# A change to a kernel

A Trainium2 kernel in raw Bass. Each change is traced through the code before it is run; then its result is given, and at the end why.

## The inputs

From the reference program:

~~~python
D_MODEL = 2048
BATCH = 1
SEQ = 512
DEPTH = 1
DEC_BATCH = 8
DEC_SEQ = 1
PAST_LEN = 2048
PAGE_SIZE = 128
MIX_WIDTH = D_MODEL
ATTN_WIDTH = MIX_WIDTH // 2
N_ATTN_HEADS = 8
DV = ATTN_WIDTH // N_ATTN_HEADS
DK = DV // 2
D_INNER = MIX_WIDTH - ATTN_WIDTH
SSM_HEADDIM = 64
N_SSM_HEADS = D_INNER // SSM_HEADDIM
N_GROUPS = 2
HEADS_PER_GROUP = N_SSM_HEADS // N_GROUPS
D_STATE = 128
CONV_W = 4
CONV_DIM = D_INNER + 2 * N_GROUPS * D_STATE
CHUNK = 128
Q_BLOCK = 128
D_FF = 4 * D_MODEL
PLE_DIM = 256
D_PROJ = 3 * ATTN_WIDTH + D_INNER + CONV_DIM + N_SSM_HEADS
NORM_EPS = 1e-6
SUBLN_EPS = 1e-5
kernel_name = "hymba_diffattn_ssd_step"
~~~

The reference program's inputs, by name, type and shape:

~~~text
x_prompt: float32 [1, 512, 2048]
x_sample: float32 [8, 1, 2048]
p_prompt: float32 [1, 1, 512, 256]
p_sample: float32 [1, 8, 1, 256]
cache_k: float32 [1, 160, 128, 8, 128]
cache_v: float32 [1, 160, 128, 8, 128]
page_table: int32 [8, 16]
state_ssm: float32 [1, 8, 16, 64, 128]
state_conv: float32 [1, 8, 3, 1536]
g_mix: float32 [1, 2048]
w_in: float32 [1, 2048, 5648]
lambda_q1: float32 [1, 64]
lambda_k1: float32 [1, 64]
lambda_q2: float32 [1, 64]
lambda_k2: float32 [1, 64]
w_subln: float32 [1, 128]
conv_w: float32 [1, 4, 1536]
conv_b: float32 [1, 1536]
dt_bias: float32 [1, 16]
a_log: float32 [1, 16]
d_skip: float32 [1, 16]
w_ssm_norm: float32 [1, 1024]
w_out: float32 [1, 2048, 2048]
g_ffn: float32 [1, 2048]
w_up: float32 [1, 2048, 8192]
w_down: float32 [1, 8192, 2048]
w_ple: float32 [1, 256, 2048]
w_ple_norm: float32 [1, 2048]
w_ple_gate: float32 [1, 2048, 2048]
g_final: float32 [2048]
~~~

## The kernel

This version passes the check below. Parts that the changes do not touch are left out, as marked.

~~~python
from contextlib import ExitStack
import concourse.bass as bass
from concourse import mybir
F32 = mybir.dt.float32
F32R = mybir.dt.float32r
I32 = mybir.dt.int32
ALU = mybir.AluOpType
ACT = mybir.ActivationFunctionType
AX = mybir.AxisListType.X
P = 128
D_MODEL = 2048
KT = D_MODEL // P
SEQ = 512
NB = 8
T = SEQ + NB
# ... lines 16 to 18 left out
PAGES = PAST // P
POOL = NB * PAGES + NB * PAGES // 4
AW = 1024
# ... lines 22 to 29 left out
CONV_DIM = 1536
CW = 4
CT = CONV_DIM // P
D_PROJ = 3 * AW + 1024 + CONV_DIM + NSH
# ... lines 34 to 43 left out
TZ = 16
TY = 8
JOBS = CT + 8
# ... lines 47 to 58 left out
def at(c, k, i):
    return c if i is None else i * k + c
class Chain:
    def __init__(self, eng, sem):
        self.eng, self.sem, self.n = eng, sem, 0
# ... lines 64 to 67 left out
def build(nc, d, d_out):
    ctx = ExitStack()
    with ctx:
        base = (nc.sbuf_base + 31) // 32 * 32
        sizes = [("RAW", 8192), ("WH", 8192), ("WL", 8192), ("UH", 33280), ("UL", 33280),
                 ("PJ", PT * T * 4), ("XX", 37504), ("CC", 9216)]
# ... lines 74 to 77 left out
        def sb(name, shape, dt, where, delta=0):
            return nc.alloc_sbuf_tensor_at(name, [P] + shape, dt, offset=off[where] + delta)[:]
        raw = sb("raw", [2, 1024], F32, "RAW")
# ... lines 81 to 84 left out
        pj = sb("pj", [PT, T], F32, "PJ")
# ... lines 86 to 99 left out
        gcol = const("gcol", [G_CB + CT])
        cwcol = const("cwcol", [CW * CT])
        cst = const("cst", [CT, NB * 3])
        dtt = const("dtt", [T])
        lamc = const("lamc", [4, DK])
        lams = const("lams", [8])
        epsc = const("epsc", [2])
        ssx = const("ssx", [8])
        hcol = const("hcol", [4])
        rowm = const("rowm", [NB])
        nmx = const("nmx", [3, 2])
        sums = const("sums", [3, 2])
        ptab = const("ptab", [NB * PAGES], I32)
        rsum = const("rsum", [3, 2])
        halfs = const("halfs", [2])
        xt = sb("xt", [QB, D_MODEL], F32, "PJ")
        xs = sb("xs", [D_MODEL], F32, "PJ", 32768)
        junk = sb("junk", [D_MODEL], F32, "XX")
        junk2 = sb("junk2", [D_MODEL], F32, "XX", 25088)
        rdiag = sb("rdiag", [QB, P], F32, "XX", 8192)
        grow = sb("grow", [P], F32, "XX", 16384)
        cwrow = sb("cwrow", [P], F32, "XX", 16896)
        cstrow = sb("cstrow", [CONV_DIM], F32, "XX", 17408)
        kpage = sb("kpage", [4, AW], F32, "XX")
        sc = sb("sc", [NB, PAGES + 1, 16], F32, "XX", 16384)
        qbc = sb("qbc", [2, AW], F32, "XX", 25088)
# ... lines 126 to 132 stand in the diff
        vtok = sb("vtok", [QB, AW], F32, "UH", 16384)
        kstok = sb("kstok", [AW], F32, "UH", 36864)
        vstok = sb("vstok", [AW], F32, "UH", 40960)
        xbtok = sb("xbtok", [CONV_DIM], F32, "UH", 45056)
        dist = sb("dist", [896], F32, "UH", 51200)
        alibi = sb("alibi", [896], F32, "UH", 54784)
        wd = sb("wd", [NB, PAGES + 1, NH], F32, "UH", 58368)
        dbias = sb("dbias", [PAGES, 16], F32, "XX", 25088)
        dmx = sb("dmx", [P], F32, "XX", 26112)
        ddiag = sb("ddiag", [P], F32, "XX", 26624)
        drc = sb("drc", [P], F32, "XX", 27136)
        ddist = sb("ddist", [PAGES], F32, "XX", 27648)
        dm1 = sb("dm1", [1], F32, "XX", 27712)
        qk = sb("qk", [NH, NB], F32, "XX", 33280)
        sn = sb("sn", [16], F32, "XX", 37440)
        bcc = sb("bcc", [2, NB, NS], F32, "UH", 16384)
        acsh = sb("acsh", [SEQ], F32R, "UH", 28672)
        acsl = sb("acsl", [SEQ], F32R, "UH", 30720)
        bcj = sb("bcj", [NS], F32, "UH", 24576)
        stt = sb("stt", [2, NB, NS], F32, "XX", 16384)
        bx = sb("bx", [NB, NS], F32, "XX", 24576)
        tmp = sb("tmp", [2, T], F32, "XX", 28672)
        acs = sb("acs", [SEQ], F32, "XX", 32832)
# ... lines 156 to 160 left out
            t = sb(name, shape, F32, "XX", mpos[0])
# ... lines 162 to 183 left out
        xd = sb("xd", [QB, AW], F32, "UH", 32768)
        xdd = sb("xdd", [QB, AW], F32, "XX")
        sall = sb("sall", [QB, AW], F32, "UH")
# ... lines 187 to 195 left out
        oacc = sb("oacc", [AW], F32, "WL", 4096)
# ... lines 197 to 201 left out
        cs4 = sb("cs4", [CT, NB, 3], F32, "UH", 43168)
        csr = sb("csr", [CT, NB], F32, "UH", 44320)
        hT = pj[:, 0:KT, :]
        eT = pj[:, KT:2 * KT, :]
        xt3 = sb("xt3", [QB, D_MODEL], F32, "PJ", KT * T * 4)
        xs3 = sb("xs3", [D_MODEL], F32, "PJ", 2 * KT * T * 4)
        yt = sb("yt", [QB, D_MODEL], F32, "PJ", KT * T * 4)
        ys = sb("ys", [D_MODEL], F32, "PJ", 2 * KT * T * 4)
        hh = sb("hh", [2, 4, T], F32R, "PJ", KT * T * 4)
        hl = sb("hl", [2, 4, T], F32R, "PJ", (KT + 8) * T * 4)
# ... lines 212 to 220 left out
        q_scr = nc.dram_tensor("q_scr", (NB, AW), F32, kind="Internal").ap()
# ... lines 222 to 225 left out
        def sem(name):
            names[name] = ctx.enter_context(nc.semaphore(name))
            return names[name]
        raw_landed = [sem("raw_landed0"), sem("raw_landed1")]
        hi_ready, lo_ready, w_used = sem("hi_ready"), sem("lo_ready"), sem("w_used")
        group_free = sem("group_free")
        dve_step, act_step, pool_step = sem("dve_step"), sem("act_step"), sem("pool_step")
        s_x = sem("x_landed")
        s_xs, s_small, s_rest = sem("xs_landed"), sem("gains_landed"), sem("small_rest_landed")
        s_const, s_gt, s_gc = sem("consts_ready"), sem("gain_turned"), sem("gain_copied")
        s_sq, s_ss, s_rt = sem("squares_of_vector"), sem("squares_summed"), sem("rstd_by_token")
        s_rb, s_rd = sem("rstd_spread"), sem("rstd_copied")
        s_xT, s_uh, s_ul = sem("x_turned"), sem("u_hi"), sem("u_lo")
        s_xsT, s_us = sem("xs_turned"), sem("us_done")
        s_qt, s_qtc, s_qscr, s_qbc = sem("q_turned"), sem("q_rows"), sem("q_stored"), sem("q_spread")
        s_pt = sem("page_table_landed")
        s_kp = [sem(f"k_landed{i}") for i in range(4)]
        s_km, s_kr = sem("k_multiplied"), sem("k_reduced")
        s_zst, s_zout = sem("z_staged"), sem("z_stored")
        s_kt, s_vt, s_kto, s_vto = sem("k_turned"), sem("v_turned"), sem("k_rows"), sem("v_rows")
        s_rt3 = sem("rows_turned")
        s_kso, s_vso = sem("ks_rows"), sem("vs_xb_rows")
        s_out = sem("outputs_stored")
        s_kst_out = sem("k_prompt_stored")
# ... lines 250 to 256 stand in the diff
        s_lam, s_lame = sem("lam_products"), sem("lam_exp")
        a_s, a_b, a_nm, a_e = sem("scores"), sem("biased"), sem("neg_max"), sem("exp_done")
        a_rs, a_e1, a_w, a_t = sem("inv_sum"), sem("second_scaled"), sem("weights"), sem("w_turned")
        a_wt, a_o, a_oc = sem("w_turned_copied"), sem("attn_out"), sem("attn_out_copied")
        n_q, n_s, n_rt, n_o = sem("head_sq"), sem("head_sum"), sem("head_root"), sem("head_normed")
        c_dv, c_de = sem("conv_dec_sum"), sem("conv_dec_sigmoid")
        c_i, c_v, c_e, c_m = sem("conv_first"), sem("conv_sum"), sem("sigmoid_ready"), sem("conv_act")
        d_v, d_s = sem("dt_vector_steps"), sem("dt_scalar_steps")
        e_t, e_c, e_dx = sem("turned_steps"), sem("copied_steps"), sem("decay_exp_states")
        e_xt, e_xd, e_xdd = sem("x_rows_turned"), sem("x_rows"), sem("x_rows_decayed")
        e_bc, e_cb, e_cbc = sem("b_rows"), sem("cb_product"), sem("cb_copied")
        e_st, e_sm, e_sc = sem("states"), sem("state_decayed"), sem("state_ready")
        f_a, f_d, f_e, f_c = sem("acs_spread"), sem("seg"), sem("seg_exp"), sem("acs_exp")
        f_m, f_cm, f_y, f_yc = sem("mask_product"), sem("c_decayed"), sem("y_product"), sem("y_ready")
        f_cv = sem("c_decayed_odd")
        f_ft, f_fc = sem("final_turned"), sem("final_copied")
        g_bc, g_bs, g_bb = sem("bc_rows"), sem("bc_stored"), sem("bc_spread")
        g_xd = sem("x_dt")
        g_in = [sem("st_landed0"), sem("st_landed1")]
        g_c, g_r = sem("st_times_c"), sem("st_reduced")
        g_bd = sem("b_dot_c")
        u_in, u_n, u_out = sem("b_st_reloaded"), sem("st_new"), sem("st_stored")
        gated_at = lambda t: t + 1 if t < 4 else t + 2
# ... lines 280 to 286 stand in the diff
        h_pl = sem("p_lo")
        h_e, h_q, h_a = sem("h_ready"), sem("sq_ready"), sem("sq_added")
        h_s, h_rt = sem("norm_sum"), sem("norm_root")
        m_t, m_q, m_l = sem("relu_scaled"), sem("hidden_hi"), sem("hidden_lo")
        p_e, p_q = sem("e_ready"), sem("first_half_squared")
        x_i, x_m = sem("e_rstd_ready"), sem("e_scaled")
        x_e, x_r, x_h = sem("gate_sigmoid"), sem("gate_times_e"), sem("h_final")
        y_g, y_s, y_t, y_c = sem("gfin_landed"), sem("y_rstd"), sem("y_turned"), sem("y_copied_act")
        y_p, y_d = sem("y_gained_pool"), sem("y_copied_dve")
        Y_BANKS = (4, 5, 6, 7, 1, 2, 3)
        def y_quarter(u):
            q, r_ = u // 4, u % 4
            n = P if q < QB else NB
            dst = yt[:, q] if q < QB else ys[0:NB]
            c0, c1 = r_ * 512, (r_ + 1) * 512
            return ps[0:n, Y_BANKS[u % 7], :], dst[:, c0:c1], ssx[0:n, q:q + 1], gfin[0:n, c0:c1]
        y_out = sem("y_stored")
        block = ctx.enter_context(nc.Block())
        UN = NH * QB
        def wcols(w, row, col, rows=512, cols=256):
            return w[bass.ds(row, rows), bass.ds(col, cols)].rearrange("(k p) n -> p k n", p=P)
        w_in, w_out, w_up, w_down = d["w_in"][0], d["w_out"][0], d["w_up"][0], d["w_down"][0]
        w_ple, w_gate = d["w_ple"][0], d["w_ple_gate"][0]
# ... lines 310 to 318 left out
        def _(sp):
# ... lines 320 to 322 left out
            def load(src, c, per=0, i=None, elems=1024, k=4):
                sp.wait_ge(lo_ready, at(c + 1, per, i))
                dst = raw[:, c % 2, 0:elems].rearrange("p (k n) -> p k n", k=k)
                sp.dma_start(dst, src).then_inc(raw_landed[c % 2], 16)
            def load_in(c, i=None, per=8):
                g, k = c // 4, c % 4
                load(wcols(w_in, 512 * k, at(256 * g, 64 * per, i)), c, per, i)
            def pages(c, i):
                for pg in range(2 * c, 2 * c + 2):
                    idx = sp.value_load(ptab[0:1, bass.ds(at(pg, 32, i), 1)], min_val=0, max_val=POOL - 1)
                    sp.wait_ge(s_kr, at(pg + 1, 32, i))
                    sp.dma_start(kpage[:, pg % 4, :], d["cache_k"][0][bass.ds(idx, 1)]
                                 .rearrange("o t h d -> (o t) (h d)")).then_inc(s_kp[pg % 4], 16)
            def spread_q(b, i):
                if b:
                    sp.wait_ge(s_km, at(16 * (b - 1) + 1, 32, i))
                sp.dma_start(qbc[:, b % 2], q_scr[bass.ds(at(b, 2, i), 1), :].to_broadcast([P, AW]))\
                    .then_inc(s_qbc, 16)
            sp.dma_start(ptab[0:1, :], d["page_table"].rearrange("b g -> (b g)").unsqueeze(0)).then_inc(s_pt, 16)
# ... lines 342 to 344 left out
            with sp.Fori(0, 2) as i:
                for j in range(8):
                    load_in(4 + j, i)
            sp.wait_ge(s_qscr, 16)
            spread_q(0, None)
            pages(0, None)
            with sp.Fori(0, 3) as i:
                for j in range(16):
                    if j % 8 == 4:
                        spread_q(j // 8 + 1, i)
                    pages(j + 1, i)
                    load_in(20 + j, i, 16)
            for j in range(48, 64):
                if j == 52:
                    spread_q(7, None)
                if j < 63:
                    pages(j + 1, None)
                load_in(20 + j)
            for c in range(84, SL_DT):
                load_in(c)
            for c in range(2):
                sp.wait_ge(lo_ready, SL_DT + c + 1)
                sp.dma_start(raw[:, c % 2, :].rearrange("p (k n) -> p k n", k=8)[:, :, 0:NSH],
                             wcols(w_in, 1024 * c, D_PROJ - NSH, 1024, NSH)).then_inc(raw_landed[c % 2], 16)
# ... lines 369 to 393 stand in the diff
            sp.dma_start(d_out["k_sample"][0, :, 0].rearrange("b h d -> b (h d)"), kstok[0:NB, :])\
                .then_inc(s_out, 16)
            sp.wait_ge(s_vso, 1)
            sp.dma_start(d_out["v_sample"][0, :, 0].rearrange("b h d -> b (h d)"), vstok[0:NB, :])\
                .then_inc(s_out, 16)
            sp.wait_ge(s_vso, 3)
# ... lines 400 to 419 stand in the diff
            sp.dma_start(d_out["ssm_prompt"][0, 0].rearrange("(t h) p n -> (h p) t n", h=2), fst)\
                .then_inc(s_out, 16)
            for t in range(6):
                sp.wait_ge(g_c, t + 1)
                sp.dma_start(stt[:, t % 2], src[(t + 2) * P:(t + 3) * P]).then_inc(g_in[t % 2], 16)
            sp.wait_ge(g_r, 8)
            sp.dma_start(ptok, d["p_prompt"][0, 0].rearrange("(q p) n -> p q n", p=P)).then_inc(h_p, 16)
            sp.dma_start(pstok[0:NB, :], d["p_sample"][0, :, 0]).then_inc(h_p, 16)
            sp.wait_ge(z_s, 2)
            sp.wait_ge(f_yc, 8)
            sp.wait_ge(z_q, dec_squared_at[1])
            for q in range(QB):
                sp.dma_start(xt3[:, q, :], d["x_prompt"][0, q * P:(q + 1) * P, :]).then_inc(h_x, 16)
            sp.dma_start(xs3[0:NB, :], d["x_sample"][:, 0, :]).then_inc(h_x, 16)
            with sp.Fori(0, 7) as i:
                for j in range(4):
                    load_out(SL_OUT + 4 + j, i)
            def load_up(n, chunk, per_c, per_n, i):
                for j in range(8):
                    g, k = j // 4, j % 4
                    load(wcols(w_up, 512 * k, at(512 * chunk + 256 * g, 512 * per_c, i)), n + j, per_n, i)
            def load_down(n, chunk, per_c, per_n, i):
                for j in range(8):
                    load(wcols(w_down, at(512 * chunk, 512 * per_c, i), 256 * j), n + j, per_n, i)
# ... lines 444 to 455 left out
            with sp.Fori(0, 8) as i:
                for j in range(4):
                    load(wcols(w_gate, 512 * j, at(0, 256, i)), SL_GATE + j, 4, i)
# ... lines 459 to 472 left out
        def _(act):
            A = act.activation
            chain = Chain(act, act_step)
            act.sem_inc(s_zout, 16)
# ... lines 477 to 482 left out
            act.dma_start(grow[G_CB:G_CB + CT], vec("conv_b")).then_inc(s_small, 16)
            act.dma_start(cwrow[0:CW * CT], d["conv_w"][0].rearrange("j (t p) -> (j t) p", p=P))\
# ... lines 485 to 492 left out
            def hi(c, per=0, i=None, elems=1024):
                act.wait_ge(raw_landed[c % 2], at(16 * (c // 2 + 1), 8 * per, i))
                act.wait_ge(w_used, at(c + 1, per, i))
# ... lines 496 to 521 left out
            for c in range(4, 90):
# ... lines 523 to 532 left out
                if c in (53, 57, 61, 65):
                    m = (c - 53) // 4
                    act.wait_ge(s_zst, m + 1)
                    act.dma_start(z_scr[2 * m:2 * m + 2].rearrange("t p n -> p t n"), zst).then_inc(s_zout, 16)
# ... lines 537 to 577 left out
            def a_tap(j):
# ... lines 579 to 583 left out
                A(yb[:, j % 4, 0:SEQ], pj[:, TX + j, 0:SEQ], ACT.Identity,
                  bias=gcol[:, G_CB + j:G_CB + j + 1],
                  scale=cwcol[:, 3 * CT + j:3 * CT + j + 1]).then_inc(c_i, 1)
            def a_sigmoid(j):
                if j >= 4:
                    act.wait_ge(c_m, j - 3)
                if j < CT:
                    if j == 0:
                        act.wait_ge(s_nv, 1)
                        act.wait_ge(s_out, 16 * 6)
                    act.wait_ge(c_v, j + 1)
                    A(eb[:, j % 4, 0:SEQ], yb[:, j % 4, 0:SEQ], ACT.Sigmoid).then_inc(c_e, 1)
                else:
                    if j == CT:
                        act.wait_ge(z_in, 16)
                    A(eb[:, j % 4], pj[:, TZ + j - CT, :], ACT.Sigmoid).then_inc(c_e, 1)
# ... lines 600 to 602 left out
            for s in range(UN + 7):
# ... lines 604 to 615 left out
                if 8 <= s < UN + 4 and s % QB == 2:
                    head_root(s // QB - 2)
                if s == 7:
                    act.wait_ge(d_v, 1)
                    A(sp5[1][0:NSH], sp5[1][0:NSH], ACT.Exp, scale=-1.0).then_inc(d_s, 1)
                    A(hcol[0:NSH, 2:3], hcol[0:NSH, 1:2], ACT.Exp).then_inc(d_s, 1)
                if s == 9:
                    act.wait_ge(d_v, 2)
                    A(sp5[3][0:NSH], sp5[2][0:NSH], ACT.Ln).then_inc(d_s, 1)
                if s == 31:
                    act.wait_ge(e_t, 3)
                    act.wait_ge(s_dor, 2)
                    A(decb, ps[:, 7, 256:320].rearrange("p (h c) -> p h c", c=QB), ACT.Exp).then_inc(e_dx, 1)
                if s == 32:
                    act.wait_ge(e_c, 4)
                    A(dsk, dsk, ACT.Exp).then_inc(e_dx, 1)
                if s == 37:
                    for g in range(2):
                        act.wait_ge(e_t, g + 4)
                        A(btok[:, :, g, :], ps[:, 6 + g, :].rearrange("p (c n) -> p c n", c=QB), ACT.Copy)\
                            .then_inc(e_bc, 1)
                if s == 15:
                    act.wait_ge(d_v, 3)
# ... lines 639 to 647 stand in the diff
            act.wait_ge(e_t, 6)
            A(bcrow[0:NB], ps[0:NB, 6, :].rearrange("p (k n) -> p k n", k=4), ACT.Copy).then_inc(g_bc, 1)
            act.wait_ge(g_bc, 1)
            act.dma_start(bc_scr, bcrow[0:NB]).then_inc(g_bs, 16)
            act.wait_ge(s_dor, 2)
            A(hq8.rearrange("p (h b) -> p h b", b=NB), pj[:, TQ:TQ + NH, SEQ:T], ACT.Square)\
                .then_inc(n_q, 1)
# ... lines 655 to 661 stand in the diff
                act.dma_start(bcc[:, k], bc_scr[:, 2 + k].unsqueeze(0).to_broadcast([P, NB, NS]))\
                    .then_inc(g_bb, 16)
            act.wait_ge(g_bd, 2)
            act.dma_start(bd_scr, bcr[0:NB]).then_inc(g_bs, 16)
            act.wait_ge(g_bs, 32)
            act.dma_start(bcd, bd_scr.unsqueeze(0).to_broadcast([P, NB, 2])).then_inc(g_bb, 16)
            act.wait_ge(f_ft, 1)
            A(fst, ps[:, 0:2, :].rearrange("p b (t n) -> p (b t) n", n=NS), ACT.Copy).then_inc(f_fc, 1)
            def gated_square(t):
                act.wait_ge(z_y, gated_at(t))
                A(pj[:, TZ + t, 0:SEQ], pj[:, TY + t, 0:SEQ], ACT.Square).then_inc(z_q, 1)
            def dec_square(g):
                act.wait_ge(z_y, dec_gated_at[g])
                A(pj[:, TZ + 4 * g:TZ + 4 * g + 4, SEQ:T], pj[:, TY + 4 * g:TY + 4 * g + 4, SEQ:T],
                  ACT.Square).then_inc(z_q, 1)
            def gated_root(g):
                act.wait_ge(z_s, g + 1)
                A(halves(tmp[:, g]), ps[:, 2 * g:2 * g + 2, 0:HALF], ACT.Sqrt, bias=epsc[:, 0:1],
                  scale=1.0 / 512).then_inc(z_rt, 1)
            for h in range(NSH):
                act.wait_ge(f_a, h + 1)
                act.wait_ge(f_d, h + 1)
# ... lines 684 to 711 left out
            def square(c, per, i):
                act.wait_ge(h_e, at(c + 1, per, i))
                act.wait_ge(h_a, at(c + 1, per, i))
                src = hT[:, bass.ds(at(2 * c, 2 * per, i), 2), :] if i is not None else hT[:, 2 * c:2 * c + 2, :]
# ... lines 716 to 737 left out
            def hidden(c, per, i, slot, m):
                act.wait_ge(m_t, at(2 * (c + 1), 2 * per, i))
                act.wait_ge(m_l, at(c + 1, per, i))
# ... lines 741 to 804 left out
            def gate(c):
# ... lines 806 to 809 left out
                act.sem_inc(group_free, 1)
# ... lines 811 to 835 left out
        def _(pool):
            step = Chain(pool, pool_step)
            pool.sem_inc(s_km, 1)
# ... lines 839 to 853 left out
            with pool.Fori(0, NB // 2) as i:
                for b in range(2):
                    pool.wait_ge(s_qbc, at(16 * (b + 1), 32, i))
                    for pg in range(PAGES * b, PAGES * (b + 1)):
                        s = pg % 4
                        pool.wait_ge(s_kp[s], at(16 * (pg // 4 + 1), 8 * PAGES, i))
# ... lines 860 to 890 left out
            pool.wait_ge(c_m, JOBS)
# ... lines 892 to 912 left out
            pool.sem_inc(h_a, 1)
            def add_squares(c, per, i, sq_=sq):
                pool.wait_ge(h_q, at(c + 1, per, i))
# ... lines 916 to 918 left out
                pool.wait_ge(h_a, at(c + 2, per, i))
            n0 = step.n
            with pool.Fori(0, 8) as i:
# ... lines 922 to 935 left out
                add_squares(8 + g, 0, None, (sq, tm)[g % 2])
            pool.wait_ge(h_rt, 2)
            step(pool.memset(acc, 0.0))
            n0 = step.n
            pool.wait_ge(x_i, 1)
            for c in range(8):
                if c == 0:
                    for e in range(2):
                        pool.tensor_tensor(eT[:, 2 * e:2 * e + 2, :], eT[:, 2 * e:2 * e + 2, :],
                                           rstd.unsqueeze(1).to_broadcast([P, 2, T]), ALU.mult).then_inc(x_m, 1)
                elif c < 7:
                    e = c + 1
                    pool.tensor_tensor(eT[:, 2 * e:2 * e + 2, :], eT[:, 2 * e:2 * e + 2, :],
                                       rstd.unsqueeze(1).to_broadcast([P, 2, T]), ALU.mult).then_inc(x_m, 1)
                step.n = n0 + c
                add_squares(16 + c, 0, None)
            step.n = n0 + 8
            pool.wait_ge(y_g, 16)
            for q in range(QB + 1):
                pool.wait_ge(y_c, q + 1)
                _, dst, _, gain = y_quarter(4 * q)
                pool.tensor_tensor(dst, dst, gain, ALU.mult).then_inc(y_p, 1)
# ... lines 958 to 964 stand in the diff
            pe.wait_ge(s_small, 16 * 8)
            pe.transpose(ps[:, 0, 0:G_CB + CT], grow[0:G_CB + CT, :], ident[0:G_CB + CT, 0:G_CB + CT]).then_inc(s_gt, 1)
            pe.transpose(ps[:, 1, 0:48], cwrow[0:48, :], ident[0:48, 0:48]).then_inc(s_gt, 1)
            for t in range(CT):
                last = pe.transpose(ps[:, 2, 24 * t:24 * t + 24], cstrow[0:24, t * P:(t + 1) * P],
                                    ident[0:24, 0:24])
            last.then_inc(s_gt, 1)
            pe.wait_ge(s_xs, 16)
            for k in range(KT):
                last = pe.transpose(ps[:, 3, 8 * k:8 * k + 8], xs[0:NB, k * P:(k + 1) * P],
                                    ident[0:NB, 0:NB])
            last.then_inc(s_xsT, 1)
            pe.wait_ge(s_x, 16 * QB)
            def turn_x(k):
                if k >= 4:
                    pe.wait_ge(s_ul, k - 3)
                for q in range(QB):
                    last = pe.transpose(ps[:, 4 + k % 4, q * P:(q + 1) * P], xt[:, q, k * P:(k + 1) * P], ident)
                last.then_inc(s_xT, 1)
            for k in range(8):
                turn_x(k)
            pe.wait_ge(s_gc, 4)
            pe.wait_ge(s_us, 1)
            def slab(c, per, i, kts, ms, first, last, bank, kstep, mstep=P):
                pe.wait_ge(lo_ready, at(c + 3, per, i))
# ... lines 990 to 1005 left out
            def group(n, g, per_n, per_g, i):
                pe.wait_ge(group_free, at(g + 1, per_g, i))
# ... lines 1008 to 1055 left out
                mm(ps[:, 0, 0:P], ones, ddiag, start=True, stop=True).then_inc(s_dp, 1)
            for g in range(5, 8):
                group(4 * g, g, 0, 0, None)
            group_with(8, {2: new_scores})
            pe.wait_ge(s_sn, 3)
            for g in range(9, 20):
                group(4 * g, g, 0, 0, None)
            group_with(20, {2: max_turned})
            pe.wait_ge(s_dv, 2)
            group_with(21, {0: max_spread})
            pe.wait_ge(s_dv, 3)
            pe.wait_ge(group_free, G_DT + 1)
            for j in range(2):
                slab(SL_DT + j, 0, None, [(k, uh[:, 8 * j + k], ul[:, 8 * j + k]) for k in range(8)], 1,
                     j == 0, j == 1, GB[G_DT % 2], P)
                if j == 0:
                    pe.wait_ge(s_dv, 4)
                    mm(ps[:, 2, 0:P], ones, dmx, start=True, stop=True).then_inc(s_dp, 1)
            pe.wait_ge(group_free, G_OUT + 2)
            for base_t, b in ((TV, 6), (TK, 4)):
                for t in range(NH):
                    last = pe.transpose(ps[0:NB, b + t // 4, t % 4 * P:(t % 4 + 1) * P],
                                        pj[:, base_t + t, SEQ:T], ident)
# ... lines 1079 to 1090 stand in the diff
            for t in range(2 * NH):
                base_t, out = (TK, s_kt) if t < NH else (TV, s_vt)
                if 4 <= t < NH + 4:
                    pe.wait_ge(s_kto, t - 3)
                elif t >= NH + 4:
                    pe.wait_ge(s_vto, t - NH - 3)
                for q in range(QB):
                    last = pe.transpose(ps[:, t % 4, q * P:(q + 1) * P], pj[:, base_t + t % NH, q * P:(q + 1) * P],
                                        ident)
                last.then_inc(out, 1)
                if t == 3:
                    pe.wait_ge(s_kso, 1)
                    for k in range(8):
                        last = pe.transpose(ps[0:NB + 3, 4 + k // 4, k % 4 * P:(k % 4 + 1) * P],
                                            pj[:, TX + k, SEQ - 3:T], ident)
                    last.then_inc(s_rt3, 1)
                if t == 5:
                    pe.wait_ge(s_wz, 1)
                    for f in range(2):
                        for j in range(4):
                            last = mm(ps[32 * j:32 * j + 32, 6 + f, :], wnew[0:NB, 32 * j:32 * j + 32],
                                      vstok[0:NB, f * 512:(f + 1) * 512], start=True, stop=False,
                                      tile_position=(0, 32 * j))
                    last.then_inc(s_nv, 1)
                    page_values(0)
                if t == 6:
                    pe.wait_ge(s_vso, 2)
                    for k in range(8, CT):
# ... lines 1119 to 1265 left out
            def gated_sum(t):
                pe.wait_ge(z_q, squared_at[t])
                b = 2 * (t // 4)
                for f in range(2):
                    hi_c = min((f + 1) * HALF, SEQ)
                    mm(ps[:, b + f, 0:hi_c - f * HALF], ones, pj[:, TZ + t, f * HALF:hi_c],
                       start=(t % 4 == 0), stop=(t % 4 == 3))
            def dec_sum(g):
                pe.wait_ge(z_q, dec_squared_at[g])
                for t in range(4 * g, 4 * g + 4):
                    last = mm(ps[:, 2 * g + 1, SEQ - HALF:HALF], ones, pj[:, TZ + t, SEQ:T],
# ... lines 1277 to 1350 left out
            def down(n, g, per_n, per_g, i, slot, c, per_c):
                pe.wait_ge(m_l, at(2 * c + 3, 2 * per_c, i))
                for j in range(8):
                    pe.wait_ge(group_free, at(g + j + 1, per_g, i))
# ... lines 1355 to 1413 left out
        def _(dve):
            tt, stt_, ts = dve.tensor_tensor, dve.scalar_tensor_tensor, dve.tensor_scalar
            link = Chain(dve, dve_step)
            dve.sem_inc(lo_ready, 2)
            dve.sem_inc(s_kr, 4)
            def lo(c, per=0, i=None, elems=1024):
                dve.wait_ge(hi_ready, at(c + 1, per, i))
# ... lines 1421 to 1423 left out
            dve.tensor_copy(gcol, ps[:, 0, 0:G_CB + CT]).then_inc(s_gc, 1)
            dve.tensor_copy(cwcol, ps[:, 1, 0:48]).then_inc(s_gc, 1)
            dve.tensor_copy(cst, ps[:, 2, 0:288].rearrange("p (t n) -> p t n", t=CT)).then_inc(s_gc, 1)
# ... lines 1427 to 1502 left out
            for c in range(88):
# ... lines 1504 to 1523 left out
                if c % 4 == 3:
# ... lines 1525 to 1529 left out
                    elif g < 16:
                        dve.wait_ge(s_zout, 16 * (g - 11))
# ... lines 1532 to 1535 left out
                        dve.sem_inc(group_free, 1)
# ... lines 1537 to 1549 left out
            def biased(u):
                h, q = u // QB, u % QB
                n = (q + 1) * P
                if q == 0:
                    link(ts(alibi, dist, SLOPES[h] / SCALE, None, ALU.mult))
                if u >= 3:
                    dve.wait_ge(a_t, u - 2)
                x0 = 384 - q * P
                for c in range(2):
                    dve.wait_ge(a_s, 2 * u + c + 1)
                    dve.tensor_tensor_reduce(se[:, u % 3, c, 0:n], ps[:, (2 * u + c) % 3, 0:n],
                                             alibi[:, x0:x0 + n], 1.0, LOW, ALU.add, ALU.max,
                                             nmx[:, u % 3, c:c + 1]).then_inc(a_b, 1)
                dve.wait_ge(a_b, 2 * u + 2)
                ts(nmx[:, u % 3, :], nmx[:, u % 3, :], -SCALE, None, ALU.mult).then_inc(a_nm, 1)
            def inverse(u):
                dve.wait_ge(a_e, 2 * u + 2)
                link(dve.reciprocal(rsum[:, u % 3, :], sums[:, u % 3, :]))
                ts(rsum[:, u % 3, 1:2], rsum[:, u % 3, 1:2], lams[:, 3:4], None, ALU.mult).then_inc(a_rs, 1)
            def weights(u):
                n = (u % QB + 1) * P
                dve.wait_ge(a_e1, u + 1)
                stt_(se[:, u % 3, 0, 0:n], se[:, u % 3, 0, 0:n], rsum[:, u % 3, 0:1], se[:, u % 3, 1, 0:n],
# ... lines 1573 to 1579 stand in the diff
            dve.tensor_copy(wnew[0:NB].rearrange("p (j e h) -> p j e h", j=4, h=NH)[:, :, 0:2],
                            wd[0:NB, :, PAGES, :].rearrange("p (j e) h -> p j e h", e=2)).then_inc(s_wz, 1)
            for n in range(5):
                place(n)
            dve.wait_ge(s_dc, 12)
            def taps(j):
                dve.wait_ge(c_i, j + 1)
                for k in (2, 1, 0):
                    back = 3 - k
                    y_ = yb[:, j % 4, back:SEQ]
                    ins = stt_(y_, pj[:, TX + j, 0:SEQ - back], cwcol[:, k * CT + j:k * CT + j + 1], y_,
                               ALU.mult, ALU.add)
                    if k:
                        link(ins)
                    else:
                        ins.then_inc(c_v, 1)
            def silu(j):
                dve.wait_ge(c_e, j + 1)
                n = SEQ if j < CT else T
                e_ = eb[:, j % 4, 0:n]
                if j < CT:
                    tt(pj[:, TX + j, 0:SEQ], yb[:, j % 4, 0:SEQ], e_, ALU.mult).then_inc(c_m, 1)
                else:
                    z_ = pj[:, TZ + j - CT, :]
                    tt(z_, z_, e_, ALU.mult).then_inc(c_m, 1)
            def head_norm(h, o_, q_):
                dve.wait_ge(n_rt, h + 1)
                link(dve.reciprocal(q_, q_))
                if h == NH:
                    q_ = q_.rearrange("p (h b) -> p h b", b=NB)
                stt_(o_, o_, gcol[:, G_SUB:G_SUB + 1], q_, ALU.mult, ALU.mult).then_inc(n_o, 1)
# ... lines 1611 to 1616 stand in the diff
                    dve.wait_ge(d_s, 2)
                    ts(U, E, 1.0, None, ALU.add).then_inc(d_v, 1)
                elif k == 2:
                    dve.wait_ge(d_s, 3)
                    link(ts(U, U, -1.0, None, ALU.add))
                    link(ts(M, U, 0.0, None, ALU.is_equal))
                    link(tt(U, U, M, ALU.add))
                    link(tt(L, L, M, ALU.add))
                elif k == 3:
                    link(dve.reciprocal(U, U))
                    link(tt(L, L, U, ALU.mult))
                    link(tt(L, L, E, ALU.mult))
                elif k == 4:
                    link(stt_(dtt[0:NSH], X, 0.0, L, ALU.max, ALU.add))
                    link(ts(hcol[0:NSH, 2:3], hcol[0:NSH, 2:3], -1.0, None, ALU.mult))
                    ts(M, dtt[0:NSH], hcol[0:NSH, 2:3], None, ALU.mult).then_inc(d_v, 1)
                else:
                    dve.wait_ge(d_v, 3)
                    link(dve.memset(U, 1.0))
                    for c in range(QB):
                        link(dve.tensor_tensor_scan(acs[0:NSH, c * P:(c + 1) * P], U[:, c * P:(c + 1) * P],
                                                    M[:, c * P:(c + 1) * P], 0.0, ALU.mult, ALU.add))
                    link(dve.tensor_copy(ecat[0:NSH, NB:2 * NB], dtt[0:NSH, SEQ:T]))
# ... lines 1640 to 1657 left out
                tt(xdt, pj[:, CX:CX + 8, SEQ:T], ecol[:, :, NB:2 * NB], ALU.mult).then_inc(g_xd, 1)
            cw = cwcol.rearrange("p (j t) -> p t j", t=CT)
            xnew = pj[:, TX:TX + CT, SEQ:T]
            for s in range(UN + 7):
                if s < UN:
                    biased(s)
                if 1 <= s <= UN:
                    inverse(s - 1)
                if 2 <= s < UN + 2:
                    weights(s - 2)
                if s + 5 < 4 * NB:
                    place(s + 5)
                if s == 3:
                    dve.wait_ge(s_out, 16 * 6)
                    dve.wait_ge(s_nv, 1)
                    link(tt(cs4, cst.rearrange("p t (b j) -> p t b j", j=3),
                            cw[:, :, 0:3].unsqueeze(2).to_broadcast([P, CT, NB, 3]), ALU.mult))
                    link(dve.tensor_reduce(csr, cs4, AX, ALU.add))
                    link(tt(csr, csr, gcol[:, G_CB:G_CB + CT].unsqueeze(2).to_broadcast([P, CT, NB]), ALU.add))
                    link(tt(xnew, xnew, cw[:, :, 3:4].to_broadcast([P, CT, NB]), ALU.mult))
                    tt(xnew, xnew, csr, ALU.add).then_inc(c_dv, 1)
                if s == 5:
                    dve.wait_ge(c_de, 1)
# ... lines 1681 to 1693 stand in the diff
                    dve.wait_ge(s_dos, 1)
                    dve.wait_ge(e_t, 3)
                    dve.tensor_copy(pj[:, TQ:TQ + NH, SEQ:T],
                                    ps[:, 7, 0:64].rearrange("p (h b) -> p h b", h=NH)).then_inc(s_dor, 1)
                if s == 31:
                    columns()
                if 33 <= s < 37:
                    for t in (2 * (s - 33), 2 * (s - 33) + 1):
                        x_rows(t)
                if 8 <= s < UN + 4 and s % QB == 3:
                    h = s // QB - 2
                    head_norm(h, pj[:, TQ + h, 0:SEQ], hq)
            for g in range(2):
                dve.wait_ge(e_cb, g + 1)
                dve.tensor_copy(cbt[:, g], ps[:, 3 + g, :].rearrange("p (c n) -> p c n", c=QB)).then_inc(e_cbc, 1)
            dve.wait_ge(a_o, NH)
            link(dve.tensor_copy(selr[0:NSH], ident[0:NSH, 0:NSH]))
            link(dve.tensor_copy(acsh[0:NSH], acs[0:NSH]))
            tt(acsl[0:NSH], acs[0:NSH], acsh[0:NSH].bitcast(F32), ALU.subtract).then_inc(e_c, 1)
            for c in range(QB):
                for g in range(2):
                    src = ps[:, 2 * (c % 2) + g, :]
                    dst = sall[:, c, g * 512:(g + 1) * 512]
# ... lines 1717 to 1729 left out
            for s in range(10):
# ... lines 1731 to 1756 left out
                if s >= 2:
# ... lines 1758 to 1763 left out
                    tt(y_, y_, pj[:, TZ + t, 0:SEQ], ALU.mult).then_inc(z_y, 1)
                if s in (5, 9):
# ... lines 1766 to 1776 left out
                    tt(pj[:, TY + 4 * g:TY + 4 * g + 4, SEQ:T], ysd[:, r],
                       pj[:, TZ + 4 * g:TZ + 4 * g + 4, SEQ:T], ALU.mult).then_inc(z_y, 1)
# ... lines 1779 to 1808 left out
            for g in range(8):
# ... lines 1810 to 1818 left out
                dve.sem_inc(group_free, 1)
            for k in range(12, KT):
                u_lo(k)
            dve.sem_inc(m_l, 1)
            def relu(n, g, c, per_n, per_c, i):
                dve.wait_ge(w_used, at(n, per_n, i))
# ... lines 1825 to 1827 left out
                dve.wait_ge(m_t, at(2 * c + 2, 2 * per_c, i))
                dve.sem_inc(group_free, 1)
            def hidden_lo(c, per_c, i, slot, m):
                dve.wait_ge(m_q, at(c + 1, per_c, i))
# ... lines 1832 to 1843 left out
            def down_add(n, g, j, per_n, i):
                dve.wait_ge(w_used, at(n + j + 1, per_n, i))
# ... lines 1846 to 1874 left out
            for g in range(8):
# ... lines 1876 to 1888 left out
                dve.sem_inc(group_free, 1)
            lo(SL_GATE + 2)
            lo(SL_GATE + 3)
            dve.sem_inc(x_h, 1)
# ... lines 1893 to 1922 left out
INPUTS = ["x_prompt", "x_sample", "p_prompt", "p_sample", "cache_k", "cache_v", "page_table", "state_ssm",
# ... lines 1924 to 1946 left out
~~~

## The check

Each version is built for the chip and then run in the instruction-level simulator with its race detector on. The run must end, and the outputs must be finite and agree with the reference within bounds. A version can fail by a data race, a semaphore race, a deadlock, NaN or inf, wrong values, a read of memory that it has not written, or a refusal by the build. The simulator fills memory that was never written with NaN and refuses most reads of bytes that still belong to an earlier tile.

## Change 1, to the kernel above

~~~diff
--- before.py
+++ after.py
@@ -126,7 +126,10 @@
         zst = sb("zst", [2, T], F32, "XX", 33280)
         qtok1 = sb("qtok1", [AW], F32, "XX", 33280)
         xsg = sb("xsg", [KT, NB], F32, "XX", 24576)
-        vpage = [sb("vpage0", [4, AW], F32, "XX"), sb("vpage1", [4, AW], F32, "RAW")]
+        vpage = [sb("vpage0", [4, AW], F32, "XX"), sb("vpage1", [4, AW], F32, "RAW"),
+                 sb("vpage2", [4, AW], F32, "PJ", TZ * T * 4)]
+        V_SET = [0, 1, 0, 1] + [(n - 2) % 3 for n in range(4, 28)] + [0, 1, 0, 1]
+        V_TURN = [V_SET[:n].count(V_SET[n]) for n in range(4 * NB)]
         se = sb("se", [3, 2, SEQ], F32, "XX", 20480)
         ktok = sb("ktok", [QB, AW], F32, "UH")
         wt = sb("wt", [2, QB, SEQ], F32, "UH")
@@ -250,7 +253,7 @@
         s_sn = sem("new_score_steps")
         s_dc = sem("dist_ready")
         s_dv, s_dp, s_dex = sem("dec_vector_steps"), sem("dec_tensor_steps"), sem("dec_exp")
-        s_vp = [sem(f"v_landed{i}") for i in range(2)]
+        s_vp = [sem(f"v_landed{i}") for i in range(3)]
         s_vu, s_wz = sem("v_used"), sem("page_weights_placed")
         s_nv = sem("new_values_added")
         s_dos, s_dor = sem("dec_out_selected"), sem("dec_out_copied")
@@ -280,7 +283,7 @@
         dec_gated_at = (5, 10)
         squared_at = (1, 2, 3, 4, 6, 8, 9, 10)
         dec_squared_at = (5, 7)
-        z_in, g_y, z_y = sem("z_landed"), sem("dec_y_ready"), sem("gated")
+        z_in, z_y = sem("z_landed"), sem("gated")
         z_q, z_s, z_rt, z_o, z_h, z_l = (sem("gated_sq"), sem("gated_sum"), sem("gated_rms"),
                                         sem("gated_norm"), sem("mix_hi"), sem("mix_lo"))
         h_x, h_p, h_pt, h_pc = sem("x3_landed"), sem("p_landed"), sem("p_turned"), sem("p_hi")
@@ -369,25 +372,25 @@
             def load_out(c, i=None):
                 g, k = (c - SL_OUT) // 4, (c - SL_OUT) % 4
                 load(wcols(w_out, 512 * k, at(256 * g, 256, i)), c, 4, i)
-            def value_pages(u, i):
+            def value_pages(u, used, i):
                 for j in range(4):
-                    idx = sp.value_load(ptab[0:1, bass.ds(at(32 * j + u, 4, i), 1)], min_val=0,
+                    idx = sp.value_load(ptab[0:1, bass.ds(at(32 * j + u, 3, i), 1)], min_val=0,
                                         max_val=POOL - 1)
-                    if j == 0:
-                        sp.wait_ge(s_vu, at(u + 1, 4, i))
-                    sp.dma_start(vpage[u % 2][:, j, :], d["cache_v"][0][bass.ds(idx, 1)]
-                                 .rearrange("o t h d -> (o t) (h d)")).then_inc(s_vp[u % 2], 16)
+                    if j == 0 and used is not None:
+                        sp.wait_ge(s_vu, at(used, 3, i))
+                    sp.dma_start(vpage[V_SET[u]][:, j, :], d["cache_v"][0][bass.ds(idx, 1)]
+                                 .rearrange("o t h d -> (o t) (h d)")).then_inc(s_vp[V_SET[u]], 16)
             sp.wait_ge(s_kr, 4 + NB * PAGES)
-            value_pages(0, None)
+            value_pages(0, None, None)
             sp.wait_ge(w_used, SL_OUT + 2)
-            value_pages(1, None)
-            value_pages(2, None)
+            value_pages(1, None, None)
+            value_pages(2, 1, None)
             sp.wait_ge(s_kto, NH)
             sp.dma_start(d_out["k_prompt"][0, 0].rearrange("(q p) h d -> p q (h d)", p=P), ktok)\
                 .then_inc(s_kst_out, 16)
-            for u in range(3, 5):
-                value_pages(u, None)
+            value_pages(3, 2, None)
             sp.wait_ge(s_vto, NH)
+            value_pages(4, None, None)
             sp.dma_start(d_out["v_prompt"][0, 0].rearrange("(q p) h d -> p q (h d)", p=P), vtok)\
                 .then_inc(s_out, 16)
             sp.wait_ge(s_kso, 1)
@@ -400,20 +403,22 @@
             sp.dma_start(d_out["conv_prompt"][0, 0], xbtok[0:3, :]).then_inc(s_out, 16)
             sp.dma_start(d_out["conv_sample"][0, :, 2], xbtok[3:11, :]).then_inc(s_out, 16)
             sp.dma_start(d_out["conv_sample"][0, :, 0:2], d["state_conv"][0, :, 1:3]).then_inc(s_out, 16)
-            for u in range(5, 7):
-                value_pages(u, None)
+            value_pages(5, 3, None)
+            value_pages(6, 4, None)
+            with sp.Fori(0, 7) as i:
+                for u in range(7, 10):
+                    value_pages(u, u - 2, i)
+            sp.wait_ge(s_vu, 26)
             sp.wait_ge(s_zout, 16 * 5)
             sp.dma_start(pj[:, TZ:TZ + 8, :], z_scr.rearrange("t p n -> p t n")).then_inc(z_in, 16)
-            value_pages(7, None)
-            with sp.Fori(0, NB - 2) as i:
-                for u in range(8, 12):
-                    value_pages(u, i)
+            for u in range(28, 32):
+                value_pages(u, u - 1, None)
             src = d["state_ssm"][0].rearrange("b h p n -> (h p) b n")
             sp.wait_ge(a_t, UN)
             sp.wait_ge(n_o, NH - 1)
             for t in range(2):
                 sp.dma_start(stt[:, t], src[t * P:(t + 1) * P]).then_inc(g_in[t], 16)
-            sp.wait_ge(s_vu, 2 + 4 * NB)
+            sp.wait_ge(s_vu, 4 * NB)
             for c in range(SL_OUT, SL_OUT + 4):
                 load_out(c)
             sp.wait_ge(f_fc, 1)
@@ -639,9 +644,12 @@
                     A(ecat[0:NSH, 0:NB], sp5[4][0:NSH, SEQ:T], ACT.Exp).then_inc(d_s, 1)
                 if 3 <= s < CT + 3:
                     a_tap(s - 3)
-                if s % 2 == 0 and 6 <= s < JOBS + 6:
+                if s % 2 == 0 and 6 <= s < CT + 6:
                     a_sigmoid(s - 6)
                     a_sigmoid(s - 5)
+                if s % 2 == 0 and 24 <= s < 32:
+                    a_sigmoid(CT + s - 24)
+                    a_sigmoid(CT + s - 23)
                 if s == 4:
                     act.wait_ge(c_dv, 1)
                     A(csr, pj[:, TX:TX + CT, SEQ:T], ACT.Sigmoid).then_inc(c_de, 1)
@@ -655,7 +663,7 @@
             head_root(NH - 1, hq7, bank=6)
             head_root(NH, hq8, 7, 64)
             act.wait_ge(g_bs, 16)
-            act.wait_ge(s_vu, 4 * NB + 2)
+            act.wait_ge(s_vu, 4 * NB)
             hi(SL_OUT)
             hi(SL_OUT + 1)
             for k in range(2):
@@ -958,7 +966,6 @@
         @block.tensor
         def _(pe):
             pe.sem_inc(w_used, 2)
-            pe.sem_inc(s_vu, 2)
             pe.sem_inc(group_free, 2)
             mm = pe.matmul
             pe.wait_ge(s_const, 4)
@@ -1079,12 +1086,12 @@
                 last.then_inc(s_rt3, 1)
             def page_values(n):
                 pe.wait_ge(s_wz, n + 2)
-                pe.wait_ge(s_vp[n % 2], 64 * (n // 2 + 1))
+                pe.wait_ge(s_vp[V_SET[n]], 64 * (V_TURN[n] + 1))
                 w0 = 8 - 8 * (n // PAGES)
                 for f in range(2):
                     for j in range(4):
                         last = mm(ps[32 * j:32 * j + 32, 6 + f, :], zpad[:, n % 2, j, w0:w0 + 32],
-                                  vpage[n % 2][:, j, f * 512:(f + 1) * 512],
+                                  vpage[V_SET[n]][:, j, f * 512:(f + 1) * 512],
                                   start=False, stop=(n == 4 * NB - 1))
                 last.then_inc(s_vu, 1)
             pe.wait_ge(s_vso, 1)
@@ -1573,7 +1580,7 @@
                      ALU.mult, ALU.add).then_inc(a_w, 1)
             def place(n):
                 if n >= 2:
-                    dve.wait_ge(s_vu, 2 + n - 1)
+                    dve.wait_ge(s_vu, n - 1)
                 dve.tensor_copy(zpad[:, n % 2, :, 8:16], wd[:, n // PAGES:NB:2, n % PAGES, :]).then_inc(s_wz, 1)
             link(dve.memset(zpad, 0.0))
             link(dve.memset(wnew[0:NB], 0.0))
@@ -1611,6 +1618,7 @@
             X, E, U, L, M = [v[0:NSH] for v in sp5]
             def dt_step(k):
                 if k == 0:
+                    dve.wait_ge(s_zout, 16 * 5)
                     link(ts(X, dtt[0:NSH], hcol[0:NSH, 0:1], None, ALU.add))
                     stt_(E, X, -1.0, X, ALU.mult, ALU.max).then_inc(d_v, 1)
                 elif k == 1:
@@ -1681,13 +1689,16 @@
                     link(tt(xnew, xnew, csr, ALU.mult))
                 if 4 <= s < CT + 4:
                     taps(s - 4)
-                if s % 2 and 7 <= s < JOBS + 7:
+                if s % 2 and 7 <= s < CT + 7:
                     silu(s - 7)
                     silu(s - 6)
+                if s % 2 and 25 <= s < 33:
+                    silu(CT + s - 25)
+                    silu(CT + s - 24)
                 if s in (6, 8, 10, 12, 13, 15):
                     dt_step((6, 8, 10, 12, 13, 15).index(s))
                 if s == 28:
-                    dve.wait_ge(s_vu, 2 + 4 * NB)
+                    dve.wait_ge(s_vu, 4 * NB)
                     dve.tensor_copy(oacc.rearrange("p (f n) -> p f n", f=2), ps[:, 6:8, :])\
                         .then_inc(s_dor, 1)
                 if s == 31:
~~~

### Trace

1. Hunks in order.
 - vpage2 is a third V buffer in PJ at `TZ * T * 4`; V_SET and V_TURN are tables.
 - s_vp grows from two to three semaphores.
 - The name g_y goes.
 - SP: value_pages takes an explicit `used` count, pages 4 to 27 rotate, and the z reload moves to after page 27.
 - SP's last wait on s_vu loses its +2.
 - ACT: the z sigmoids move to s = 24..30; its s_vu wait becomes 32.
 - PE: the priming `sem_inc(s_vu, 2)` goes; page_values reads V_SET and V_TURN.
 - DVE: place waits for n - 1, dt_step(0) gains a wait on s_zout, the z silus move to s = 25..31, and the s = 28 wait becomes 32.

2. Space. `TZ * T * 4` = 16*520*4 = 33280. The buffer is 4*1024*4 = 16384 bytes, ending at 49664. Tiles 16 to 23 of pj end at 24*2080 = 49920, so it lies inside the z tiles and takes no new SBUF. A float32 moving operand [128, 512] is the same shape as before.

3. V_SET by hand: pages 0..3 give 0,1,0,1; 4→2, 5→0, 6→1, 7→2, 8→0, 9→1; 25→2, 26→0, 27→1; 28..31 give 0,1,0,1. In the Fori, u = 7,8,9 use sets 2,0,1 and a trip adds 3, so the Python-time set stays right. Seven trips cover 7..27. The table index is at most 96+27 = 123 of 128.

4. Is every buffer free before it is refilled? Page 2 (set 0, last page 0) waits 1; page 3 waits 2; page 5 (last page 2) waits 3; page 6 (last page 3) waits 4. In the loop the last user is u-3 and the wait is u-2: page 7 waits 5, page 16 waits 14, page 27 waits 25. Page 28 takes set 0, last page 26, and waits 27; page 29 waits 28; page 30 (last page 28) waits 29; page 31 (last page 29) waits 30. The increment sits on the last matmul of a page, and TensorE matmuls complete in program order, so each count is exact.

5. Landing counts. Four loads add 64 to `s_vp[V_SET[u]]`. Page 4 has turn 0 and waits 64; page 7 waits 128 on set 2; page 25 has turn 7 and waits 512. The next four loads on a semaphore are issued only after PE has used the earlier page, which itself waited for the full count. No partial completions of two pages can mix there, which is the hazard the Trainium skill's DMA page warns of.

6. The primed 2 is gone. `place(n)` now waits n-1, meaning page n-2 is used, which is what zpad's two slots need. Printed waits on s_vu are 32 in SP, ACT and DVE, with 26 before z. None keeps the offset. Page 0 and page 1 no longer wait on s_vu; they still follow `s_kr` and `w_used`, which guard XX and RAW.

7. Who owns tiles 16 to 23 when page 4 arrives? The z groups are 12 to 15 and are staged through zst, which fits tiles 16 to 23 holding V. The V tiles are read by the sample transposes, then by the transposes for t = 8..15, whose copies raise s_vto. `sp.wait_ge(s_vto, NH)` now precedes `value_pages(4, None, None)`. The exact value of TV stands in unseen lines; if it is 16, this wait closes the overwrite.

8. Can that wait close a cycle? It would if PE ran page_values(4) before t = 15. Page 0 runs at t = 5; the later calls are left out. DVE needs page 2 used for place(4), page 3 used at s = 0, and page 4 used only at s = 1. So nothing printed forces page 4 inside the transposing loop. This remains the main unseen point.

9. The z reload. The last set 2 page is 25, and `sp.wait_ge(s_vu, 26)` covers it. Pages 26 and 27 use XX and RAW. z_scr is complete at `s_zout` 80: 16 primed plus four stores of 16. The z load then overwrites only spent bytes.

10. Does ACT wait for z in a circle? ACT s = 24 waits z_in, needing page 25. DVE at s = 22 runs place(27), which waits 26, so page 25 must already be reachable without DVE s = 23. Its place(25) is issued at s = 20. SP issued pages 26 and 27 before the wait, and then sends z without needing ACT. Page 28 waits 27 and comes before DVE s = 26, whose place(31) wants 30. No cycle is visible.

11. Job counts. x jobs: ACT s = 6..16 gives 0..11, DVE s = 7..17 gives 0..11. z jobs: ACT 24,26,28,30 gives 12..19; DVE 25,27,29,31 gives 12..19. Slot reuse: job 16 at ACT 28 needs c_m 13, from DVE 25; job 19 at ACT 30 needs 16, from DVE 27. All twenty reach `pool.wait_ge(c_m, JOBS)`.

12. Does the longer life of eb meet a new owner? Its address is left out. sigmoid(0) waits for s_nv and six stores, which suggests the kstok/vstok area of UH, later under xd (UH 32768 to 49152). x_rows starts at DVE s = 33, after silu at s = 31. The oacc write at s = 28 is in WL, elsewhere on that reading. ACT's decb at s = 31 waits `s_dor` 2, which DVE raises after its last silu in program order.

13. The z reload's old place also held back later pages until s_zout was 80, so DVE s = 6 inherited that order. zst is XX 33280 to 37440, and the scratch sp5 may lie there. The added `dve.wait_ge(s_zout, 16 * 5)` stands before the first X write and restores it; ACT's sp5 writes follow d_v. acs is written later still, in dt_step 5.

14. g_y appears in no printed line, and a new s_vp element takes its place, so the semaphore total is unchanged. A use in unseen lines would be a build error; none is shown.

15. Weighing. Buffer reuse, landing counts, z order and job slots all close. The riskiest access is page 4's DMA onto the V tiles, closed by `sp.wait_ge(s_vto, NH)`; the remaining doubt is the unseen place of page_values(4), where a hang could arise. The forecast is a pass.

Verdict before the run: it passes the check (chance of passing: 79 in 100).

### Result

The version passed the check. It also gave the right result on a Trainium2 chip.

## Why change 1 passed

A near version failed with a data race:

~~~text
RaceCondition: Single-core race (core 0)
WRITE(sp0_156) without proper synchronization with prior op READ(zst_85) that updates z_stored to 80, but this WRITE only waited on z_stored >= 64. The prior op is SDMA packets on HWDGE queue of Activation (qActDynamicHW) engines 0,1,2,3,4,5,6,7,8,9,10,11,12,13,14,15 (#19 on engine 0).
Prior Instruction I-3475 : ACT DMACopy wait:S[z_staged]>=4 out=[dt.float32@z_scr_set+399360:[[520, 128], [66560, 2], [1, 520]]] in=[dt.float32@zst_85_set:[[1040, 128], [520, 2], [1, 520]]] queue=qActDynamicHW mode=Copy oob_is_err=True cce_op=AluOpType.bypass single_packet=False ant_dge_precooked=True  update:S[z_stored]+=16
[cut]
~~~

From that version to this one:

~~~diff
--- before.py
+++ after.py
@@ -1619,4 +1619,5 @@
             def dt_step(k):
                 if k == 0:
+                    dve.wait_ge(s_zout, 16 * 5)
                     link(ts(X, dtt[0:NSH], hcol[0:NSH, 0:1], None, ALU.add))
                     stt_(E, X, -1.0, X, ALU.mult, ALU.max).then_inc(d_v, 1)
~~~

The easiest place to break was DVE's first write of X in `dt_step(0)`. X is sp5[0], which the message names sp0, and it overlays zst.

Before the change, SP waited `s_zout, 16 * 5` ahead of the z reload, and page 7 came after that wait. `place(9)` at s = 4 needs page 7 used, so DVE reached s = 6 only after all z stores had landed. The change moves the reload behind `sp.wait_ge(s_vu, 26)`, and pages 7 to 27 no longer carry that order. DVE's own last staging wait, `16 * (g - 11)` at g = 15, gives only 64.

The near version lacks `dve.wait_ge(s_zout, 16 * 5)`. Its message reports exactly this: WRITE(sp0_156) had waited on z_stored >= 64, while the ACT DMA still reading zst_85 raises z_stored to 80. I-3475 waits z_staged >= 4, so it is the fourth and last z store. With 16 primed and four stores of 16, only 80 shows that zst has been read.

The deciding rule is that another engine may overwrite a DMA's source only once it knows the DMA complete, here by its full completion count. The Trainium skill's page on DMA bandwidth and descriptors makes the full increment the signal that a DMA is complete. The code gives 80, and the message confirms the pair.

The trace in hindsight. The forecast was right. Step 13 decided it: it saw that the old z wait had ordered DVE s = 6 through the pages and that the added wait "restores it". It could only say that sp5 "may lie there", since the layout is left out; the message confirms the overlap of sp0 and zst. Step 7 assumed TV is 16, step 8 left the place of `page_values(4)` open, step 12 guessed the address of eb, and step 14 could not see every use of g_y. The pass settles the hang and build doubts for this version, and the simulator found no race over the V tiles or eb. The chip run gave the right result.

To carry over. When a wait on one queue is moved later, list the writes on other engines that it ordered indirectly through the work behind it, and check that each still waits for the last DMA's full count on bytes that are reused.
